# A change to a kernel

A Trainium2 kernel in raw Bass. Each change is traced through the code before it is run; then its result is given, and at the end why.

## The inputs

From the reference program:

~~~python
D_MODEL = 1024
BATCH = 1
SEQ = 256
DEPTH = 2
GRID_W = 64
CTX_LEN = 256
N_MIXERS = 3
N_MOD = 9
FFN_DIM = 2816
EPS = 1e-6
HYENA_ORDER = 2
HYENA_SHORT_K = 3
HYENA_EMB = 33
HYENA_BANDS = (HYENA_EMB - 1) // 2
HYENA_FILTER_HIDDEN = 64
HYENA_FAST_DECAY = 0.3
HYENA_SLOW_DECAY = 1.5
HYENA_DECAY_TARGET = 1e-2
SSM_INNER = 2 * D_MODEL
SSM_HEAD_DIM = 64
SSM_HEADS = SSM_INNER // SSM_HEAD_DIM
SSM_GROUPS = 8
HEADS_PER_GROUP = SSM_HEADS // SSM_GROUPS
SSM_STATE = 128
SSM_CONV_K = 3
SSM_CHUNK = 128
SSM_BC_DIM = SSM_GROUPS * SSM_STATE
SSM_CONV_DIM = SSM_INNER + 2 * SSM_BC_DIM
SSM_IN_DIM = SSM_INNER + SSM_CONV_DIM + 2 * SSM_HEADS
MLA_HEADS = 16
MLA_NOPE = 64
MLA_ROPE = 32
MLA_V = 64
MLA_Q_RANK = 768
MLA_KV_RANK = 256
MLA_QK = MLA_NOPE + MLA_ROPE
MLA_SCALE = MLA_QK ** -0.5
MLA_DOWN = MLA_Q_RANK + MLA_KV_RANK + MLA_ROPE
ROPE_AXIS = MLA_ROPE // 2
ROPE_BASE = 10000.0
Q_BLOCK = 128
N_HYENA = (DEPTH + N_MIXERS - 1) // N_MIXERS
N_MLA = DEPTH // N_MIXERS
~~~

The reference program's inputs, by name, type and shape:

~~~text
x: float32 [1, 256, 1024]
c: float32 [1, 1024]
ctx: float32 [1, 256, 1024]
c_ctx: float32 [1024]
ada_w: float32 [2, 1024, 9216]
ada_b: float32 [2, 9216]
ffn_in: float32 [2, 2, 1024, 5632]
ffn_out: float32 [2, 2, 2816, 1024]
hy_in_w: float32 [1, 1024, 3072]
hy_in_b: float32 [1, 3072]
hy_conv_w: float32 [1, 3, 3072]
hy_conv_b: float32 [1, 3072]
hy_pos_w1: float32 [1, 33, 64]
hy_pos_b1: float32 [1, 64]
hy_freq: float32 [1, 64]
hy_pos_w2: float32 [1, 64, 64]
hy_pos_b2: float32 [1, 64]
hy_pos_w3: float32 [1, 64, 4096]
hy_bias: float32 [1, 2, 1024]
hy_out_w: float32 [1, 1024, 1024]
hy_out_b: float32 [1, 1024]
mb_in_w: float32 [1, 1024, 6208]
mb_conv_w: float32 [1, 3, 4096]
mb_conv_b: float32 [1, 4096]
mb_dt_bias: float32 [1, 2, 32]
mb_A_log: float32 [1, 2, 32]
mb_D: float32 [1, 32]
mb_norm_w: float32 [1, 2048]
mb_out_w: float32 [1, 2048, 1024]
mla_w_down: float32 [0, 1024, 1056]
mla_q_norm: float32 [0, 768]
mla_w_uq: float32 [0, 768, 1536]
mla_kv_norm: float32 [0, 256]
mla_w_ukv: float32 [0, 256, 2048]
mla_w_o: float32 [0, 1024, 1024]
final_norm_w: float32 [1024]
~~~

## The kernel

This version passes the check below. Parts that the changes do not touch are left out, as marked.

~~~python
from contextlib import ExitStack, contextmanager
import concourse.bass as bass
from concourse import mybir
F32 = mybir.dt.float32
F32R = mybir.dt.float32r
ALU = mybir.AluOpType
ACT = mybir.ActivationFunctionType
AX = mybir.AxisListType
P = 128
D = 1024
DT = D // P
L = 256
NT = 2 * L
FFN = 2816
FT = FFN // P
INNER = 2048
IT = INNER // P
GROUPS = 8
HPG = 4
HEADS = GROUPS * HPG
HD = 64
CONVT = 32
# ... lines 23 to 46 left out
V_MB_CW = 288
# ... lines 48 to 57 left out
class Chain:
    def __init__(self, eng, sem):
        self.eng, self.sem, self.base, self.n = eng, sem, 0, 0
    def mark(self, ins):
        ins.then_inc(self.sem, 1)
        self.n += 1
    def sync(self):
        self.eng.wait_ge(self.sem, self.base + self.n)
# ... lines 66 to 84 left out
class Place:
    def __init__(self, plan, w=0, q=0, h=0, gate=0, conv=0, zf=0, norm=0):
        self.w, self.raw, self.q, self.h = plan["w"], plan["w"], plan["q"], plan["h"]
        self.gate, self.conv, self.zf, self.norm = plan["gate"], plan["conv"], plan["zf"], plan["norm"]
        for name, add in (("w", w), ("q", q), ("h", h), ("gate", gate),
                          ("conv", conv), ("zf", zf), ("norm", norm)):
            plan[name] += add
def build(nc, t, out, kscr, afscr, cscr):
# ... lines 93 to 125 left out
    with ExitStack() as ctx:
# ... lines 127 to 139 left out
        def sem(name):
            return ctx.enter_context(nc.semaphore(name))
        KB = 1024
# ... lines 143 to 169 left out
        xb = at("xb", [P, 2, 24, L], F32, big)
        csb = at("csb", [P, 8, L], F32, big + 48 * KB)
        zsb = at("zsb", [P, IT, L], F32, big + 56 * KB)
        ssb = at("ssb", [P, 2, INNER], F32, big + 72 * KB)
# ... lines 174 to 192 left out
        ee = [core(f"ee{i}", [2 * L]) for i in range(HPG)]
        mm_ = [core(f"mm{i}", [3 * L]) for i in range(HPG)]
        afb = [core(f"afb{i}", [2, L]) for i in range(HPG)]
        dm = [core(f"dm{i}", [2 * P]) for i in range(2)]
        mask = core("mask", [3, P])
        btok = at("btok", [P, 2, D], F32, o_w)
        dts = at("dts", [P, 8, L], F32, o_w + 12 * KB)
        tt = [sb(f"tt{i}", [NT]) for i in range(4)]
# ... lines 201 to 203 left out
        csx = tt[0:2] + pp
# ... lines 205 to 213 left out
        sel = sb("sel", [GROUPS, GROUPS])
        vecs = sb("vecs", [V_ALL])
        mods = [sb(f"mods{i}", [MODT, 2]) for i in range(2)]
        small = sb("small", [129])
        ones = sb("ones", [P])
        eps = sb("eps", [1])
        par = sb("par", [4])
# ... lines 221 to 226 stand in the diff
        bank = [banks[i // 2][:, i % 2, :] for i in range(8)]
        raw_in = [sem(f"raw_in{i}") for i in range(2)]
        w_hi = sem("w_hi")
        w_lo = sem("w_lo")
# ... lines 231 to 292 left out
        dt_v = sem("dt_v")
        dt_e = sem("dt_e")
        af_st = sem("af_st")
        tk_t = sem("tk_t")
        tk_out = sem("tk_out")
        tr_mm = sem("tr_mm")
        tr_out = sem("tr_out")
        tb_mm = sem("tb_mm")
        tb_out = sem("tb_out")
        st_mm = sem("st_mm")
        st_out = sem("st_out")
        s_mask = sem("s_mask")
        afb_in = [sem(f"afb_in{i}") for i in range(HPG)]
# ... lines 306 to 313 stand in the diff
        y_done = sem("y_done")
        g_sq = sem("g_sq")
        g_sum = sem("g_sum")
        g_rms = sem("g_rms")
        fin_p = sem("fin_p")
# ... lines 319 to 331 left out
        def _(sp):
            def load(r, src, k, n):
                slot = r % 2
                dst = raw[slot][:, 0:k * n].rearrange("p (k n) -> p k n", n=n)
                sp.dma_start(dst, src).then_inc(raw_in[slot], 16)
            def begin(pl):
                if pl.w:
                    sp.wait_ge(w_lo, pl.w)
            def stream(pl, count, src, k, n):
                sp.wait_ge(w_lo, pl.w)
                with sp.Fori(0, count // 2) as i:
                    for u in range(2):
                        sp.wait_ge(w_lo, i * 2 + (pl.w - 1 + u))
                        load(pl.raw + u, src(i, u), k, n)
            def ada_load(n, pieces):
                for i in range(2):
                    r = 2 * n + i
                    if r >= 2:
                        sp.wait_ge(ada_av, r - 1)
                    sp.dma_start(pieces[i][:], t["ada_rest"][r * P:r * P + P, :]).then_inc(ada_in[i], 16)
            def c_load(which, dst):
                sp.dma_start(dst[:], cscr[which].partition_broadcast(P)).then_inc(cb_in, 16)
            def ada_stream(pl, count, src, k, n, ada_pl, loads, pieces, every, bases):
                begin(pl)
                for j in range(count):
                    if pl.w - 1 + j > 0:
                        sp.wait_ge(w_lo, pl.w - 1 + j)
                    if pl.w == 0 and j < 2:
                        sp.wait_ge(k_used, j + 1)
                    load(pl.raw + j, src(j // 2, j % 2), k, n)
                    if j == 1:
                        if pl.w:
                            sp.wait_ge(w_used, pl.w)
                        else:
                            sp.wait_ge(fil_mm, 8)
                            sp.wait_ge(p_ready, 16)
                            sp.wait_ge(c_st, 16)
# ... lines 369 to 377 left out
            def ffn_stream(key, view_in, view_out):
                def bases_in():
                    sp.wait_ge(rms_bc, norms[key].norm + 1)
# ... lines 381 to 388 left out
            sp.dma_start(small[:], t["c_small"]).then_inc(s_cst, 16)
            for d in range(2):
                sp.dma_start(w3[64 * d:64 * d + 64, :].rearrange("p (o j) -> p o j", o=2),
                             t["hy_pos_w3"][0].rearrange("p (o e j) -> p o e j", o=2, e=2)[:, :, d, :]).then_inc(s_w3, 16)
            sp.dma_start(decay[:], t["c_decay"].rearrange("p (a n) -> p a n", a=2)).then_inc(s_w3, 16)
            sp.dma_start(dft[:, 0:1024], t["c_dft1"][:, 0:1024]).then_inc(s_dft, 16)
            sp.dma_start(dft[:, 1024:1280], t["c_dft2"]).then_inc(s_dft, 16)
            for k in range(DT):
                if k == 2:
                    sp.dma_start(hT[:], rows(t["x_t"])).then_inc(s_x, 16)
                sp.dma_start(ada_k[k][:], t["ada_first"][k * P:k * P + P, :]).then_inc(k_in[k], 16)
            def one_base(key):
                sp.wait_ge(rms_bc, norms[key].norm + 1)
# ... lines 402 to 407 left out
            for j in range(4):
                if j == 1:
                    sp.wait_ge(inv_mm, 16)
                if j >= 2:
                    sp.wait_ge(w_lo, HYOUT.w - 1 + j)
                load(HYOUT.raw + j, hyo_v[:, :, j * 256:j * 256 + 256], 8, 256)
            ffn_stream("01", ffi_v[0][1], ffo_v[0][1])
            ffn_stream("10", ffi_v[1][0], ffo_v[1][0])
            ada_stream(XB, 12, wide(mbi_v, INNER), 8, 256, ADA_XB, XB_LOADS, ada_rawx, 2, lambda: one_base("mb"))
            begin(DTP)
# ... lines 418 to 430 stand in the diff
                    sp.wait_ge(w_lo, MBOUT.w - 1 + i * 2 + u)
                    load(MBOUT.raw + u, mbo_v[:, :, ds(i * 256 + u * P, P)], 16, P)
            stream(ffn_in["11"], FT, ffn_in_src(ffi_v[1][1]), 8, 256)
            ffn_out_stream(ffn_out["11"], ffo_v[1][1])
            for k in range(DT):
                sp.wait_ge(fin_p, k + 1)
                sp.dma_start(out[k * P:k * P + P, :], ost[:, k, :]).then_inc(s_out, 16)
            sp.wait_ge(s_out, 16 * DT)
# ... lines 439 to 445 stand in the diff
                act.wait_ge(raw_in[r_slot], r_uses * 16)
                if w_free is not None and w_free > 0:
                    act.wait_ge(w_used, w_free)
                return act.activation(wh[n % 2][:, 0:cols], raw[r_slot][:, 0:cols], ACT.Copy).then_inc(w_hi, 1)
# ... lines 450 to 453 left out
            def hi_tile(q, uses, dst, src=None):
                act.wait_ge(p_ready, uses)
                act.activation(dst, src if src is not None else pp[q % 2][:, :], ACT.Copy).then_inc(p_hi, 1)
            def root(key, n=NT):
# ... lines 458 to 460 left out
                act.activation(rs[:, 0:j], bank[7][:, 0:j], ACT.Sqrt, bias=eps[:, 0:1],
                               scale=1.0 / D).then_inc(rms_done, 1)
# ... lines 463 to 474 left out
            def ffn(key, layer, k0, ada, after, n=NT):
# ... lines 476 to 482 left out
                def pair(i, last):
                    act.wait_ge(w_used, i * 2 + (pi.w + 1))
                    act.wait_ge(p_ready, i * 2 + pi.q)
                    for u in range(2):
                        act.activation(tt[u][:, 0:n], bank[u][:, 0:n], ACT.Silu).then_inc(gate_ready, 1)
# ... lines 488 to 499 left out
                def mpair(i, last):
                    for um in range(2):
                        for half in range(2):
# ... lines 503 to 505 left out
                            elif half == 0 and after is not None:
# ... lines 507 to 510 left out
            def square(pl, i, um, n):
                act.wait_ge(h_done, i * 2 + (pl.h + um + 1))
                act.wait_ge(acc_done, i * 2 + (pl.h + um - 1))
                act.activation(tt[um][:, 0:n], hT[:, i * 2 + um, 0:n], ACT.Square).then_inc(sq_done, 1)
# ... lines 515 to 526 left out
            act.activation(rs[:, 17:18], eps[:], ACT.Copy).then_inc(z_free, 3)
            act.activation(rs[:, 18:19], eps[:], ACT.Copy).then_inc(cv_silu, 2)
            for layer in range(2):
                act.wait_ge(hid_arg, layer + 1)
                act.activation(hsm[:, 1 if layer == 0 else 4, :], hsm[:, 0, :], ACT.Sin).then_inc(hid_sin, 1)
                if layer == 0:
                    act.wait_ge(s_dft, 32)
                    act.activation(dfh[:], dft[:], ACT.Copy).then_inc(dft_hi, 1)
            def squares(m0, m1):
                if m0 == 0:
                    act.wait_ge(s_x, 16)
                for m in range(m0, m1):
                    if m >= 2:
                        act.wait_ge(acc_done, m - 1)
                    act.activation(tt[m % 2][:], hT[:, m, :], ACT.Square).then_inc(sq_done, 1)
# ... lines 542 to 545 left out
            def spectra(unit, k0, k1):
                if unit > 1 and k0 == 0:
                    act.wait_ge(spec_st[unit % 2], 16)
                for kt in range(k0, k1):
                    x = unit * 5 + kt
                    act.wait_ge(spec_mm, x + 1)
                    act.activation(kst[unit % 2][:, kt, :], bank[4 + x % 2][:], ACT.Identity,
                                   scale=mask0 if kt == 2 else 1.0).then_inc(spec_out, 1)
# ... lines 554 to 574 left out
            def hy_in_pair(i, last):
                for u in range(2):
                    if i == 2 and u == 0:
# ... lines 578 to 580 left out
                        with nc.allow_non_contiguous_dma(reason="32 scalars spread over partitions"):
                            for a in range(2):
                                act.dma_start(dcol[64 * a:64 * a + 64, :], dv[a].partition_broadcast(64)).then_inc(s_par, 16)
# ... lines 584 to 587 left out
                    elif i or u:
                        next_hi(HYIN, i, u, 2)
                    act.wait_ge(w_used, i * 2 + (HYIN.w + u + 1))
                    for s in range(2):
                        m = i * 4 + (u * 2 + s)
                        act.wait_ge(hy_ready, m + 1)
                        act.activation(tt[s][:], bank[2 * u + s][:], ACT.Identity,
# ... lines 595 to 597 left out
            for conv in range(2):
                for j, b in enumerate(TURN):
                    act.wait_ge(vt_t, conv * 8 + j + 1)
                    act.activation(xh[:, b, :], bank[4 + j % 2][:], ACT.Copy).then_inc(vt_hi, 1)
            act.wait_ge(fwd_mm, 8)
            for k in range(DT):
                act.wait_ge(inv_out, 24 + k + 1)
                act.activation(xh[:, k, :], hyu[:, 8 + k, :], ACT.Copy).then_inc(y_hi, 1)
# ... lines 606 to 619 left out
            def conv_chunk(pl, i, u, split, dst, n, t0):
# ... lines 621 to 623 left out
                for s in range(2):
                    m = i * 4 + (u * 2 + s)
                    act.wait_ge(cv_silu, m + (first + 1))
                    act.activation(tt[t0 + s][:, 0:n], bank[2 * u + s][:, 0:n], ACT.Identity,
                                   bias=vecs[:, ds(m + (V_MB_CB + first), 1)],
                                   scale=vecs[:, ds(m + (V_MB_CW + CONVT + first), 1)]).then_inc(cv_in, 1)
                for s in range(2):
                    m = i * 4 + (u * 2 + s)
                    act.wait_ge(conv_free, m + (pl.conv + 1))
                    act.activation(dst(m), tt[t0 + s][:, 0:n] if n == L else
                                   tt[t0 + s][:].rearrange("p (a n) -> p a n", a=2), ACT.Silu).then_inc(cv_silu, 1)
            def xb_pair(i, last):
                for u in range(2):
                    split = lambda: (split_hi(DTP.w, 8 * P, DTP.raw % 2, DTP.raw // 2 + 1, DTP.w - 1)
                                     if last and u == 1 else next_hi(XB, i, u, 2) if i or u else None)
                    conv_chunk(XB, i, u, split, lambda m: xb[:, :, m, :], NT, 0)
# ... lines 640 to 643 left out
            act.wait_ge(dt_v, 1)
            act.activation(tt[1][64:128, :], tt[0][64:128, :], ACT.Exp, scale=-1.0).then_inc(dt_e, 1)
            act.activation(par[64:128, 2:3], par[64:128, 1:2], ACT.Exp).then_inc(dt_e, 1)
# ... lines 647 to 658 left out
                        act.activation(zsb[:, i * 4 + (u * 2 + s), :], bank[2 * u + s][:, 0:L],
                                       ACT.Silu).then_inc(z_free, 1)
            steps(act, 4, z_pair)
            act.wait_ge(dt_v, 2)
# ... lines 663 to 669 stand in the diff
                act.activation(btok[:, b // 2, (b % 2) * 512:(b % 2) * 512 + 512], bank[6 + b % 2][:],
                               ACT.Copy).then_inc(tb_out, 1)
            for g in range(GROUPS):
                act.wait_ge(st_mm, g + 1)
                act.activation(ssb[:, :, g * 256:g * 256 + 256], bank[4 + g % 2][:].rearrange("p (a n) -> p a n", a=2),
                               ACT.Copy).then_inc(st_out, 1)
            def square_y(g):
                act.wait_ge(y_done, g)
                if g > 1:
# ... lines 679 to 691 stand in the diff
                act.activation(ee[r][:, 2 * P:3 * P], afb[r][:, 1, 0:P], ACT.Exp, bias=tk[:, 1, HEADS + h:HEADS + h + 1])
                if g and r == 3:
# ... lines 694 to 699 stand in the diff
            split_hi(MBOUT.w, CW, MBOUT.raw % 2, MBOUT.raw // 2 + 1, MBOUT.w)
            act.wait_ge(g_sum, GROUPS)
            act.activation(tt[0][0:GROUPS, 0:L], bank[0][0:GROUPS, 0:L], ACT.Sqrt, bias=eps[0:GROUPS, 0:1],
                           scale=1.0 / L).then_inc(g_rms, 1)
            for g in range(GROUPS):
                hi_tile(MBN.q + g, MBN.q + g + 1, ynh[:, 2 * g:2 * g + 2, :].rearrange("p a n -> p (a n)"))
            next_hi(MBOUT, 0, 0, 2)
            def mb_pair(i, last):
                for um in range(2):
                    if not last:
                        next_hi(MBOUT, i, um, 2, ahead=2)
                    elif um == 0:
# ... lines 712 to 718 left out
        def _(dve):
            own = Chain(dve, dve_own)
            def split_lo(n_slot, count, cols, r_slot):
                dve.wait_ge(w_hi, count)
                dve.tensor_tensor(wl[n_slot][:, 0:cols], raw[r_slot][:, 0:cols],
                                  wh[n_slot][:, 0:cols].bitcast(F32), ALU.subtract).then_inc(w_lo, 1)
            def next_lo(pl, i, u, per, cols=CW):
                split_lo((pl.w + u + 1) % 2, i * per + (pl.w + u + 2), cols, (pl.raw + u + 1) % 2)
            def ada_weigh(n, pieces, c_ctx, bases, free=3):
# ... lines 728 to 740 left out
                own(dve.tensor_tensor(x, x, vecs[:, V_ADA + MODT * layer + m:V_ADA + MODT * layer + m + 2].unsqueeze(2)
                                      .to_broadcast([P, 2, 2]), ALU.add))
# ... lines 743 to 751 left out
            def norm(key, layer, k0, w, n=NT):
# ... lines 753 to 758 left out
                def second_lo():
                    dve.wait_ge(w_hi, w.w + 2)
                    dve.tensor_tensor(wl[second][:], raw[(w.raw + 1) % 2][:], wh[second][:].bitcast(F32),
                                      ALU.subtract).then_inc(w_lo, 1)
                def scaled(k):
                    for g in range(n // L):
                        tok = slice(g * L, g * L + L)
                        ins = dve.scalar_tensor_tensor(xt[:, k, tok], hT[:, k, tok], m[:, DT * (k0 + 1) + k, g:g + 1],
                                                       bank[7][:, tok], ALU.mult, ALU.mult)
                    ins.then_inc(p_ready, 1)
                def low(k):
                    dve.wait_ge(p_hi, pl.q + k + 1)
                    for g in range(n // L):
                        tok = slice(g * L, g * L + L)
                        ins = dve.scalar_tensor_tensor(xl[:, k, tok], xt[:, k, tok], m[:, DT * k0 + k, g:g + 1],
                                                       xh[:, k, tok].bitcast(F32), ALU.add, ALU.subtract)
# ... lines 775 to 781 left out
            def residual(pl, layer, k5, i, um, n, chunk_done):
                dve.wait_ge(w_used, chunk_done)
                for w in range(n // L):
                    x = hT[:, i * 2 + um, w * L:w * L + L]
                    ins = dve.scalar_tensor_tensor(x, bank[4 + um][:, w * L:w * L + L],
                                                   mods[layer][:, i * 2 + (DT * k5 + um), w:w + 1], x,
                                                   ALU.mult, ALU.add)
                ins.then_inc(h_done, 1)
            def ffn(key, layer, k0, ada, after, n=NT):
                norm(key, layer, k0, ffn_in[key], n)
                pi, po = ffn_in[key], ffn_out[key]
                def gate_lo(i):
                    for u in range(2):
                        dve.wait_ge(p_hi, i * 2 + (pi.q + u + 1))
                        dve.tensor_tensor(gl[:, i * 2 + u, 0:n], pp[(pi.q + u) % 2][:, 0:n],
                                          gh[:, i * 2 + u, 0:n].bitcast(F32), ALU.subtract).then_inc(p_lo, 1)
                def pair(i, last):
# ... lines 799 to 808 left out
                    elif i:
                        next_lo(pi, i, 1, 2)
                    dve.wait_ge(w_used, i * 2 + (pi.w + 2))
                    for u in range(2):
                        dve.wait_ge(gate_ready, i * 2 + (pi.gate + u + 1))
                        pp_free(i * 2 + (pi.q + u))
                        dve.tensor_tensor(pp[(pi.q + u) % 2][:, 0:n], tt[u][:, 0:n], bank[2 + u][:, 0:n],
# ... lines 816 to 833 left out
            def take_mods():
# ... lines 835 to 837 left out
                dve.tensor_tensor(mods[0][:, 0:2 * DT, :].rearrange("p (g s) c -> p s g c", s=4),
                                  bank[7][:].rearrange("p (s g c) -> p s g c", s=4, g=4)[:, :, :, 0:2],
                                  vecs[:, V_ADA:V_ADA + 2 * DT].rearrange("p (g s) -> p s g", s=4).unsqueeze(3)
                                  .to_broadcast([P, 4, 4, 2]), ALU.add).then_inc(mods_out, 1)
# ... lines 842 to 873 left out
            dve.tensor_tensor(dfl[:], dft[:], dfh[:].bitcast(F32), ALU.subtract).then_inc(dft_lo, 1)
            def filter_lo(q):
                dve.wait_ge(p_hi, q + 1)
                unit, j = q // 4, q % 4
                dve.tensor_tensor(fel[unit % 2][:, j % 2, j // 2, :], pp[q % 2][:],
                                  feh[unit % 2][:, j % 2, j // 2, :].bitcast(F32), ALU.subtract).then_inc(p_lo, 1)
            dve.wait_ge(s_w3, 48)
            for unit in range(4):
                cols = slice(unit % 2 * 512, unit % 2 * 512 + 512)
                for n in range(2):
# ... lines 884 to 890 left out
                    for w in range(2):
# ... lines 892 to 897 left out
                        ins = dve.tensor_tensor(pp[q % 2][:], tt[2][:], tt[3][:], ALU.subtract if w else ALU.add)
# ... lines 899 to 907 left out
            def hy_in_pair(i, last):
                for u in range(2):
# ... lines 910 to 915 left out
                    for s in range(2):
# ... lines 917 to 923 left out
                        own(dve.scalar_tensor_tensor(dst[:, :, 1:L], src[:, :, 0:L - 1], tap(0), dst[:, :, 1:L],
                                                     ALU.mult, ALU.add))
                        dve.scalar_tensor_tensor(dst[:, :, 0:L - 1], src[:, :, 1:L], tap(2), dst[:, :, 0:L - 1],
                                                 ALU.mult, ALU.add).then_inc(hy_ready, 1)
# ... lines 928 to 931 left out
            for conv in range(2):
                def turned_lo(j0):
                    for j in range(j0, j0 + 4):
                        b = TURN[j]
                        dve.wait_ge(vt_hi, conv * 8 + j + 1)
                        dve.tensor_tensor(xl[:, b, :], bank[4 + j % 2][:], xh[:, b, :].bitcast(F32),
                                          ALU.subtract).then_inc(vt_lo, 1)
                turned_lo(0)
                for unit in range(5):
# ... lines 941 to 943 left out
                    if unit < 4:
                        for n in range(4):
# ... lines 946 to 951 left out
                            w0, w1 = tt[2 * (n % 2)], tt[2 * (n % 2) + 1]
                            own.mark(dve.tensor_tensor(w0[:], bank[ft][:], ksb[:, 2 * conv + unit % 2, a, :], ALU.mult))
                            dve.tensor_tensor(w1[:], bank[2 + ft][:], ksb[:, 2 * conv + unit % 2, b_, :],
                                              ALU.mult).then_inc(cm_mul, 1)
                    if unit:
# ... lines 957 to 959 left out
                        for c in range(4):
# ... lines 961 to 965 left out
                            own(dve.scalar_tensor_tensor(src, src, vecs[:, V_HY_BIAS + 8 * conv + ch:V_HY_BIAS + 8 * conv + ch + 1],
                                                         bank[4 + c // 2][:, (c % 2) * L:(c % 2) * L + L], ALU.mult, ALU.add))
# ... lines 968 to 970 left out
            for j in range(5):
                if j < 4:
                    split_lo((HYOUT.w + j) % 2, HYOUT.w + j + 1, CW, (HYOUT.raw + j) % 2)
                if j:
                    for um in range(2):
                        m = (j - 1) * 2 + um
                        dve.wait_ge(w_used, HYOUT.w + j)
                        for w in range(2):
                            own.mark(dve.tensor_scalar(
                                tt[2 + um][:, w * L:w * L + L], bank[4 - (j - 1) % 2 * 2 + um][:, w * L:w * L + L],
                                vecs[:, V_HY_OUT_B + m:V_HY_OUT_B + m + 1], mods[0][:, 5 * DT + m, w:w + 1],
                                ALU.add, ALU.mult))
                        own.sync()
                        dve.tensor_tensor(hT[:, m, :], hT[:, m, :], tt[2 + um][:], ALU.add).then_inc(h_done, 1)
# ... lines 985 to 988 left out
            def taps(pl, i, u, s, n, t0):
# ... lines 990 to 992 left out
                dst = tt[t0 + s][:, 0:n].rearrange("p (a n) -> p a n", n=L)
                tap = lambda w: vecs[:, ds(m + (V_MB_CW + CONVT * w + first), 1)]
                dve.wait_ge(cv_in, m + (first + 1))
                own(dve.scalar_tensor_tensor(dst[:, :, 1:L], src[:, :, 0:L - 1], tap(0), dst[:, :, 1:L],
                                             ALU.mult, ALU.add))
                dve.scalar_tensor_tensor(dst[:, :, 0:L - 1], src[:, :, 1:L], tap(2), dst[:, :, 0:L - 1],
                                         ALU.mult, ALU.add).then_inc(conv_free, 1)
            def xb_pair(i, last):
                for u in range(2):
                    if last and u == 1:
                        open_lo(DTP, 8 * P)
                    elif i or u:
# ... lines 1005 to 1013 left out
            v, av, e, w = pp[0][hp, :], tt[0][hp, :], tt[1][hp, :], rs[hp, :]
# ... lines 1015 to 1017 left out
            own(dve.tensor_scalar(v, bank[4][hp, :], par[hp, 0:1], None, ALU.add))
            dve.scalar_tensor_tensor(av, v, -1.0, v, ALU.mult, ALU.max).then_inc(dt_v, 1)
            own(dve.tensor_scalar(v, v, 0.0, None, ALU.max))
            dve.wait_ge(dt_e, 2)
            own(dve.tensor_scalar(w, e, 2.0, None, ALU.add))
# ... lines 1023 to 1032 left out
            z, z2, s_ = tt[0][hp, :], tt[1][hp, :], rs[hp, :]
# ... lines 1034 to 1036 left out
            for c in (13, 11, 9, 7, 5, 3):
                own(dve.scalar_tensor_tensor(s_, s_, 1.0 / c, z2, ALU.add, ALU.mult))
            own(dve.scalar_tensor_tensor(s_, s_, 1.0, z, ALU.add, ALU.mult))
            dt = pp[1][hp, :]
            own(dve.scalar_tensor_tensor(dt, s_, 2.0, v, ALU.mult, ALU.add))
            da = pp[0][hp, :]
            own(dve.tensor_scalar(da, dt, par[hp, 2:3], -1.0, ALU.mult, ALU.mult))
            own(dve.memset(tt[0][hp, 0:L], 1.0))
            cs = rs[hp, :]
            for seg in range(2):
                own.mark(dve.tensor_tensor_scan(cs[:, seg * L:seg * L + L], tt[0][hp, 0:L],
                                                da[:, seg * L:seg * L + L], 0.0, ALU.mult, ALU.add))
# ... lines 1049 to 1057 left out
            own.mark(dve.tensor_scalar(dts[f, 0, :], rs[f, lat], -1.0, None, ALU.mult))
            own.mark(dve.scalar_tensor_tensor(dts[b, 0, :], rs[b, lat], rs[b, L - 1:L], pp[0][b, lat],
                                              ALU.subtract, ALU.subtract))
            own.mark(dve.tensor_copy(dts[hp, 1, :], pp[1][hp, lat]))
            own.mark(dve.tensor_scalar(dts[f, 3, :], rs[f, cx], rs[f, NT - 1:NT], -1.0, ALU.subtract, ALU.mult))
            dve.tensor_tensor(dts[b, 3, :], rs[b, cx], pp[0][b, cx], ALU.subtract).then_inc(dt_v, 1)
            own.sync()
            dve.tensor_scalar(dts[hp, 5, :], dts[hp, 0, :], -1.0, None, ALU.mult).then_inc(dt_v, 1)
            dve.wait_ge(dt_e, 3)
            dve.tensor_tensor(dts[hp, 2, :], dts[hp, 4, :], pp[1][hp, cx], ALU.mult).then_inc(dt_v, 1)
# ... lines 1068 to 1074 stand in the diff
                    if x0:
                        dve.wait_ge(st_mm, 2 * c + 2)
                    dve.wait_ge(tr_mm, x0 + b8 + 1)
                    for d in range(2):
                        ins = dve.tensor_tensor(
                            xtok[:, d, T, c * 512:c * 512 + 512].rearrange("p (h w) -> p h w", w=HD),
                            bank[(x0 + b8) % 4][:].rearrange("p (h w) -> p h w", w=HD),
                            tk[:, row + T, 32 * d + 8 * c:32 * d + 8 * c + 8].unsqueeze(2).to_broadcast([P, 8, HD]),
# ... lines 1083 to 1090 left out
                dve.tensor_tensor(edge.rearrange("p (a n) -> p a n", n=P), edges, mask[:, 1:3, :], ALU.mult)
                dve.tensor_copy(cb[:, P:3 * P], bank[6][:, P:3 * P]).then_inc(cb_out, 1)
            def exponents(h):
                g, r = h // HPG, h % HPG
                af, d_ = afb[r], dm[h % 2]
# ... lines 1096 to 1103 stand in the diff
                dve.wait_ge(cb_out, g + 1)
                dve.wait_ge(e_done, h + 1)
                if g:
                    dve.wait_ge(head_mm, h - 3)
                dve.tensor_tensor(mm_[r][:, 0:512], ee[r][:], bank[1 + g % 2][:], ALU.mult)
                dve.tensor_tensor(mm_[r][:, 512:768].rearrange("p (a n) -> p a n", n=P),
                                  ee[r][:].rearrange("p (a n) -> p a n", n=P)[:, 0:4:3, :],
                                  bank[3][:, g % 2 * L:g % 2 * L + L].rearrange("p (a n) -> p a n", n=P),
                                  ALU.mult).then_inc(m_done, 1)
            def gate_y(g):
# ... lines 1114 to 1129 stand in the diff
            b_dot_c(0)
            for h in range(HEADS):
                products(h)
                if h + 2 < HEADS:
                    exponents(h + 2)
                g, r = h // HPG, h % HPG
                if r == 1 and g:
                    gate_y(g)
                if r == 2 and g + 1 < GROUPS:
                    b_dot_c(g + 1)
            gate_y(GROUPS)
            open_lo(MBOUT)
            dve.wait_ge(g_rms, 1)
            dve.reciprocal(tt[0][0:GROUPS, 0:L], tt[0][0:GROUPS, 0:L]).then_inc(g_rec, 1)
            for g in range(GROUPS):
# ... lines 1145 to 1147 left out
                for mt in range(2):
                    m = 2 * g + mt
                    ins = dve.scalar_tensor_tensor(pp[q % 2][:, mt * L:mt * L + L], zsb[:, m, :],
# ... lines 1151 to 1168 left out
        def _(pool):
            def lo_tile(q, uses, dst, hi):
                pool.wait_ge(p_hi, uses)
                n = dst.shape[-1]
                pool.tensor_tensor(dst, pp[q % 2][:, 0:n], hi.bitcast(F32), ALU.subtract).then_inc(p_lo, 1)
# ... lines 1174 to 1178 left out
            def add_square(pl, i, um, n):
                pool.wait_ge(sq_done, i * 2 + (pl.h + um + 1))
                pool.wait_ge(acc_done, i * 2 + (pl.h + um))
                pool.tensor_tensor(acc[:, 0:n], acc[:, 0:n], tt[um][:, 0:n], ALU.add).then_inc(acc_done, 1)
            def add_squares(pl, zeroed, n=NT):
                pool.wait_ge(acc_zero, zeroed)
                if pl.h == 0:
                    for i in range(DT // 2):
                        for um in range(2 if i < DT // 2 - 1 else 1):
# ... lines 1188 to 1190 left out
                            pool.tensor_tensor(acc[:, 0:n], acc[:, 0:n], tt[um][:, 0:n], ALU.add).then_inc(acc_done, 1)
# ... lines 1192 to 1204 left out
            for x in range(8):
                if x > 1:
                    pool.wait_ge(inv_mm, 2 * x - 2)
                for n in range(4):
                    pool.wait_ge(cm_mul, x * 4 + n + 1)
                    pool.tensor_tensor(prod[x % 2][:, n, :], tt[2 * (n % 2)][:], tt[2 * (n % 2) + 1][:],
                                       ALU.subtract if n < 2 else ALU.add).then_inc(y_sum, 1)
            for k in range(DT):
                pool.wait_ge(y_hi, k + 1)
                pool.tensor_tensor(xl[:, k, :], hyu[:, 8 + k, :], xh[:, k, :].bitcast(F32), ALU.subtract).then_inc(y_lo, 1)
            add_squares(HYOUT, 3)
            ffn("01", 4)
# ... lines 1217 to 1225 stand in the diff
                lo_tile(MBN.q + g, MBN.q + g + 1, ynl[:, 2 * g:2 * g + 2, :].rearrange("p a n -> p (a n)"),
                        ynh[:, 2 * g:2 * g + 2, :].rearrange("p a n -> p (a n)"))
            add_squares(MBOUT, 6, L)
            ffn("11", 7, n=L)
        @block.tensor
        def _(pe):
# ... lines 1232 to 1236 left out
            def norm_sums(key, n=NT):
# ... lines 1238 to 1243 left out
                for j in range(cols):
                    ins = pe.matmul(bank[7][:, j:j + 1], tt[1][:, j * P:j * P + P], ones[:, 0:1], start=False, stop=j == cols - 1)
# ... lines 1246 to 1248 left out
            def norm_spread(key, n=NT):
# ... lines 1250 to 1252 left out
                for j in range(cols):
                    ins = pe.transpose(bank[7][:, j * P:j * P + P], rs[:, j:j + 1].to_broadcast([P, P]), ident)
# ... lines 1255 to 1401 left out
            for conv in range(2):
# ... lines 1403 to 1407 left out
                def turn_block(x, b, j):
                    if j >= 2:
                        pe.wait_ge(vt_lo, x - 1)
                    for c in range(4):
                        ins = pe.transpose(bank[4 + j % 2][:, c * P:c * P + P],
                                           hyu[:, (0 if conv else 16) + (b % 2) * 4 + c, (b // 2) * P:(b // 2) * P + P], ident)
# ... lines 1414 to 1447 left out
            for j in range(4):
# ... lines 1449 to 1451 left out
                elif j > 1:
# ... lines 1453 to 1479 left out
            for b in range(4):
                if b >= 2:
                    pe.wait_ge(tb_out, b - 1)
                for c in range(4):
                    m = IT + (b % 2) * 4 + c
                    ins = pe.transpose(bank[6 + b % 2][:, c * P:c * P + P], xb[:, 1, m, (b // 2) * P:(b // 2) * P + P], ident)
                ins.then_inc(tb_mm, 1)
            def turn_x(x0_, seg, c4):
                for T in range(2):
# ... lines 1489 to 1491 left out
                    for c in range(4):
                        ins = pe.transpose(bank[x % 4][:, c * P:c * P + P],
                                           xb[:, seg, c4 * 4 + c, T * P:T * P + P], ident)
                    ins.then_inc(tr_mm, 1)
# ... lines 1496 to 1505 left out
            pe.wait_ge(dt_v, 4)
            pe.wait_ge(tb_out, 4)
            for j in range(6):
                ins = pe.transpose(bank[7][:, 64 * j:64 * j + 64], dts[64:128, j // 2, (j % 2) * P:(j % 2) * P + P],
# ... lines 1510 to 1519 left out
            pe.wait_ge(st_out, GROUPS)
            pe.wait_ge(tk_out, 1)
            def b_dot_c(g):
                if g:
                    pe.wait_ge(cb_out, g)
                for T in range(2):
                    ins = pe.matmul(bank[6][:, T * L:T * L + L], xb[:, 0, IT + g, T * P:T * P + P], csb[:, g, :],
                                    start=True, stop=True)
                ins.then_inc(cb_mm, 1)
            def sum_squares(g):
                pe.wait_ge(g_sq, g + 1)
                for mt in range(2):
                    ins = pe.matmul(bank[0][0:GROUPS, 0:L], sel[:, g, :], tt[2][:, mt * L:mt * L + L],
                                    start=g == 0 and mt == 0, stop=g == GROUPS - 1 and mt == 1)
                ins.then_inc(g_sum, 1)
            b_dot_c(0)
            for g in range(GROUPS):
                if g >= 2:
                    pe.wait_ge(y_done, g - 1)
                for p in range(HPG // 2):
                    pair = []
                    for r in (2 * p, 2 * p + 1):
# ... lines 1542 to 1551 stand in the diff
                    for r, hc, y in pair:
                        pe.matmul(y[:, 0:P], xtok[:, 1, 0, hc], mm_[r][:, 512:640], start=False, stop=False)
                    for r, hc, y in pair:
                        pe.matmul(y[:, P:L], xtok[:, 0, 1, hc], mm_[r][:, 640:768], start=False, stop=False)
                    for r, hc, y in pair:
                        pe.matmul(y, xtok[:, 1, 1, hc], mm_[r][:, 256:512], start=False, stop=True).then_inc(head_mm, 1)
                    if p == 0 and g + 1 < GROUPS:
# ... lines 1559 to 1561 left out
            sum_squares(GROUPS - 2)
            sum_squares(GROUPS - 1)
            pe.wait_ge(g_rec, 1)
            for g in range(GROUPS):
                if g >= 3:
                    pe.wait_ge(p_ready, MBN.q + g - 2)
                pe.matmul(bank[1 + g % 3][:, 0:L], ident[0:GROUPS, g:g + 1].to_broadcast([GROUPS, P]),
                          tt[0][0:GROUPS, 0:L], start=True, stop=True).then_inc(g_bc, 1)
# ... lines 1570 to 1635 left out
def kernel(**inputs):
# ... lines 1637 to 1642 left out
    given.update(_constants())
    given.update(_layouts(inputs))
    for name, a in given.items():
        arrays[f"in_{name}"] = a
# ... lines 1647 to 1653 stand in the diff
    return _np.ascontiguousarray(r.results[0]["out_0"].T)[None]
~~~

## The check

Each version is built for the chip and then run in the instruction-level simulator with its race detector on. The run must end, and the outputs must be finite and agree with the reference within bounds. A version can fail by a data race, a semaphore race, a deadlock, NaN or inf, wrong values, a read of memory that it has not written, or a refusal by the build. The simulator fills memory that was never written with NaN and refuses most reads of bytes that still belong to an earlier tile.

## Change 1, to the kernel above

~~~diff
--- before.py
+++ after.py
@@ -221,6 +221,7 @@
         dcol = sb("dcol", [IT])
         tk = sb("tk", [6, 64])
         tkd = sb("tkd", [2, HEADS])
+        tkd_out = sem("tkd_out")
         ident = small[:, 0:P]
         mask0 = small[:, P:P + 1]
         banks = [ctx.enter_context(nc.psum_tensor(f"banks{i}", [P, 2, 512], F32)) for i in range(4)]
@@ -306,8 +307,11 @@
         cb_mm = sem("cb_mm")
         cb_out = sem("cb_out")
         d_done = sem("d_done")
+        d_done1 = sem("d_done1")
         e_done = sem("e_done")
-        ex_done = sem("ex_done")
+        cs_in = [sem(f"cs_in{r}") for r in range(HPG)]
+        cs_used = sem("cs_used")
+        dx_done = sem("dx_done")
         cs_done = sem("cs_done")
         m_done = sem("m_done")
         head_mm = sem("head_mm")
@@ -418,13 +422,20 @@
             load(DTP.raw, mbi_v[:, :, MB_IN - P:MB_IN], 8, P)
             stream(CP, 4, wide(mbi_v, INNER + 3072), 8, 256)
             stream(ZP, 8, wide(mbi_v, 0), 8, 256)
-            sp.wait_ge(af_st, 32)
+            sp.wait_ge(af_st, 64)
             for g in range(GROUPS):
                 for r in range(HPG):
                     if g:
                         sp.wait_ge(d_done, g * HPG + r - 3)
+                        sp.wait_ge(d_done1, g * HPG + r - 3)
                         sp.wait_ge(e_done, g * HPG + r - 3)
-                    sp.dma_start(afb[r][:], afscr[g * HPG + r].partition_broadcast(P)).then_inc(afb_in[r], 16)
+                    sp.dma_start(afb[r][:], afscr[0, g * HPG + r].partition_broadcast(P)).then_inc(afb_in[r], 16)
+                    if g:
+                        sp.wait_ge(cs_used, 2 * g - 1 + r // 2)
+                    elif r == 0:
+                        sp.wait_ge(dt_v, 4)
+                    sp.dma_start(csx[r][:].rearrange("p (a n) -> p a n", a=2),
+                                 afscr[1, g * HPG + r].partition_broadcast(P)).then_inc(cs_in[r], 16)
             begin(MBOUT)
             with sp.Fori(0, DT // 2) as i:
                 for u in range(2):
@@ -439,7 +450,7 @@
             sp.wait_ge(c_st, 16)
             for i in range(2):
                 sp.wait_ge(spec_st[i], 32)
-            sp.wait_ge(af_st, 32)
+            sp.wait_ge(af_st, 64)
         @block.scalar
         def _(act):
             def split_hi(n, cols, r_slot, r_uses, w_free):
@@ -663,7 +674,11 @@
             act.activation(dts[64:128, 4, :], dts[64:128, 3, :], ACT.Exp).then_inc(dt_e, 1)
             act.wait_ge(dt_v, 3)
             for d in range(2):
-                act.dma_start(afscr[:, d, :], dts[64 + 32 * d:96 + 32 * d, 5, :]).then_inc(af_st, 16)
+                act.dma_start(afscr[0, :, d, :], dts[64 + 32 * d:96 + 32 * d, 5, :]).then_inc(af_st, 16)
+            act.activation(dts[64:128, 6, :], dts[64:128, 5, :], ACT.Exp).then_inc(dt_e, 1)
+            act.wait_ge(dt_e, 4)
+            for d in range(2):
+                act.dma_start(afscr[1, :, d, :], dts[64 + 32 * d:96 + 32 * d, 6, :]).then_inc(af_st, 16)
             act.dma_start(mask[:].rearrange("p a n -> p (a n)"), t["c_mask"]).then_inc(s_mask, 16)
             for b in range(4):
                 act.wait_ge(tb_mm, b + 1)
@@ -679,13 +694,17 @@
                     act.wait_ge(g_sum, g - 1)
                 act.activation(tt[2][:], zsb[:, g * 2 - 2:g * 2, :].rearrange("p a n -> p (a n)"),
                                ACT.Square).then_inc(g_sq, 1)
+            def d_x(g):
+                for m in (2 * g, 2 * g + 1):
+                    act.activation(xb[:, 0, m, :], xb[:, 0, m, :], ACT.Copy, scale=dcol[:, m:m + 1]).then_inc(dx_done, 1)
+            act.wait_ge(tr_mm, 16)
+            d_x(0)
             for h in range(HEADS):
                 g, r = h // HPG, h % HPG
                 d_ = dm[h % 2]
+                if r == 1 and g + 1 < GROUPS:
+                    d_x(g + 1)
                 act.wait_ge(afb_in[r], 16 * g + 16)
-                if g:
-                    act.wait_ge(head_mm, h - 3)
-                act.activation(csx[r][:], afb[r][:].rearrange("p a n -> p (a n)"), ACT.Exp).then_inc(ex_done, 1)
                 if g:
                     act.wait_ge(m_done, h - 3)
                 act.activation(ee[r][:, P:2 * P], afb[r][:, 0, P:L], ACT.Exp, bias=tk[:, 0, h:h + 1])
@@ -694,6 +713,7 @@
                     square_y(g)
                 act.wait_ge(d_done, h + 1)
                 act.activation(ee[r][:, 0:P], d_[:, 0:P], ACT.Exp, bias=tk[:, 0, HEADS + h:HEADS + h + 1])
+                act.wait_ge(d_done1, h + 1)
                 act.activation(ee[r][:, 3 * P:4 * P], d_[:, P:2 * P], ACT.Exp,
                                bias=tk[:, 1, HEADS + h:HEADS + h + 1]).then_inc(e_done, 1)
             square_y(GROUPS)
@@ -1068,7 +1088,7 @@
             dve.wait_ge(tk_t, 1)
             dve.tensor_copy(tk[:].rearrange("p a n -> p (a n)"), bank[7][:, 0:384]).then_inc(tk_out, 1)
             dve.wait_ge(tk_out, 1)
-            own.mark(dve.tensor_tensor(tkd[:], tk[:, 0:2, 0:HEADS], tk[:, 0:2, HEADS:2 * HEADS], ALU.subtract))
+            dve.tensor_tensor(tkd[:], tk[:, 0:2, 0:HEADS], tk[:, 0:2, HEADS:2 * HEADS], ALU.subtract).then_inc(tkd_out, 1)
             def token_major(x0, row):
                 for b8 in range(8):
                     c, T = b8 // 2, b8 % 2
@@ -1096,8 +1116,7 @@
                 dve.wait_ge(afb_in[r], 16 * g + 16)
                 if h >= 2:
                     dve.wait_ge(e_done, h - 1)
-                dve.scalar_tensor_tensor(d_[:, 0:P], af[:, 0, 0:P], tkd[:, 0, h:h + 1], af[:, 1, 0:P], ALU.add, ALU.min)
-                dve.scalar_tensor_tensor(d_[:, P:2 * P], af[:, 0, P:L], tkd[:, 1, h:h + 1], af[:, 1, P:L],
+                dve.scalar_tensor_tensor(d_[:, 0:P], af[:, 0, 0:P], tkd[:, 0, h:h + 1], af[:, 1, 0:P],
                                          ALU.add, ALU.min).then_inc(d_done, 1)
             def products(h):
                 g, r = h // HPG, h % HPG
@@ -1114,16 +1133,12 @@
                 dve.wait_ge(head_mm, g * HPG)
                 if g > 1:
                     dve.wait_ge(y_done, g - 1)
-                for mt in range(2):
-                    m = g * 2 + (mt - 2)
-                    own.mark(dve.scalar_tensor_tensor(tt[3][:, mt * L:mt * L + L], xb[:, 0, m, :], dcol[:, m:m + 1],
-                                                      bank[4 + (g - 1) % 2][:, mt * L:mt * L + L], ALU.mult, ALU.add))
-                own.sync()
                 zz = zsb[:, g * 2 - 2:g * 2, :]
-                dve.tensor_tensor(zz, zz, tt[3][:].rearrange("p (a n) -> p a n", a=2), ALU.mult).then_inc(y_done, 1)
+                dve.tensor_tensor(zz, zz, bank[4 + (g - 1) % 2][:].rearrange("p (a n) -> p a n", a=2),
+                                  ALU.mult).then_inc(y_done, 1)
             token_major(0, 4)
             dve.wait_ge(s_mask, 16)
-            own.sync()
+            dve.wait_ge(tkd_out, 1)
             exponents(0)
             exponents(1)
             token_major(8, 2)
@@ -1217,9 +1232,22 @@
             ffn("10", 5)
             clear("mb", 2 * ADA_XB.end)
             pool.wait_ge(s_set, 1)
+            def exponent(h):
+                g, r = h // HPG, h % HPG
+                af, d_ = afb[r], dm[h % 2]
+                pool.wait_ge(afb_in[r], 16 * g + 16)
+                if h >= 2:
+                    pool.wait_ge(e_done, h - 1)
+                pool.scalar_tensor_tensor(d_[:, P:2 * P], af[:, 0, P:L], tkd[:, 1, h:h + 1], af[:, 1, P:L],
+                                          ALU.add, ALU.min).then_inc(d_done1, 1)
+            pool.wait_ge(tkd_out, 1)
+            exponent(0)
+            exponent(1)
             for h in range(HEADS):
+                if 2 <= h + 1 < HEADS:
+                    exponent(h + 1)
                 g, r = h // HPG, h % HPG
-                pool.wait_ge(ex_done, h + 1)
+                pool.wait_ge(cs_in[r], 16 * g + 16)
                 cs = csx[r][:].rearrange("p (d n) -> p d n", d=2)
                 pool.tensor_tensor(cs, cs, csb[:, g, :].unsqueeze(1).to_broadcast([P, 2, L]), ALU.mult).then_inc(cs_done, 1)
             for g in range(GROUPS):
@@ -1542,10 +1570,14 @@
                         h = g * HPG + r
                         pair.append((r, slice(h * HD, h * HD + HD),
                                      bank[4 + g % 2][r % 2 * HD:r % 2 * HD + HD, p * L:p * L + L]))
+                    m = 2 * g + p
+                    pe.wait_ge(dx_done, m + 1)
+                    pe.matmul(bank[4 + g % 2][:, p * L:p * L + L], ident, xb[:, 0, m, :], start=True, stop=False)
                     pe.wait_ge(cs_done, g * HPG + 2 * p + 2)
                     for d in range(2):
                         for r, hc, y in pair:
-                            pe.matmul(y, ssb[:, d, hc], csx[r][:, d * L:d * L + L], start=d == 0, stop=False)
+                            ins = pe.matmul(y, ssb[:, d, hc], csx[r][:, d * L:d * L + L], start=False, stop=False)
+                    ins.then_inc(cs_used, 1)
                     pe.wait_ge(m_done, g * HPG + 2 * p + 2)
                     for r, hc, y in pair:
                         pe.matmul(y, xtok[:, 0, 0, hc], mm_[r][:, 0:256], start=False, stop=False)
@@ -1647,7 +1679,7 @@
         args[name] = nc.dram_tensor(f"in_{name}", a.shape, mybir.dt.from_np(a.dtype), kind="ExternalInput").ap()
     out = nc.dram_tensor("out_0", (D, L), F32, kind="ExternalOutput").ap()
     kscr = nc.dram_tensor("filter_spectra", (P, 4, 5, 512), F32, kind="Internal").ap()
-    afscr = nc.dram_tensor("decays", (HEADS, 2, L), F32, kind="Internal").ap()
+    afscr = nc.dram_tensor("decays", (2, HEADS, 2, L), F32, kind="Internal").ap()
     cscr = nc.dram_tensor("silu_c", (2, D), F32, kind="Internal").ap()
     build(nc, args, out, kscr, afscr, cscr)
     r = _run(nc, [arrays], core_ids=[0])
~~~

### Trace

1. The hunks in order.
- Semaphores `tkd_out`, `d_done1`, `cs_in[0..3]`, `cs_used`, `dx_done` appear and `ex_done` goes: net +7.
- SP waits `af_st` for 64 and, per head, also DMAs `afscr[1, h]` into `csx[r]` (`tt[0]`, `tt[1]`, `pp[0]`, `pp[1]`). The final `af_st` wait becomes 64.
- ACT writes `dts` row 6 = Exp(row 5) and stores both rows. ACT gains `d_x`, scaling `xb[:, 0, m, :]` in place by `dcol`, and loses the `csx` Exp with its `head_mm` wait. It gains a `d_done1` wait.
- DVE counts `tkd` on `tkd_out`, keeps only the first half of `dm`, and `gate_y` multiplies straight from bank 4 or 5.
- Pool gets the second half of `dm`, and `cs_in` in place of `ex_done`.
- PE starts each pair with `ident` times `xb[:, 0, m, :]`, then accumulates, and increments `cs_used`.
- `afscr` becomes `(2, HEADS, 2, L)`.

2. Decay stores. `dt_e` increments come from ACT: tt[1] Exp 1, par Exp 2, row 4 Exp 3, row 6 Exp 4. `act.wait_ge(dt_e, 4)` therefore means row 6 is complete before its DMA. DVE waits for 2 and 3 are unaffected. Row 6 is inside `[P, 8, L]`; PE transposes `j // 2` = rows 0 to 2 only. Row 5 is ready by `dt_v` 3. The four stores give 4 x 16 = 64, and every printed wait asks for the full 64, so a partial DMA count cannot satisfy it.

3. Shapes. `afscr[1, :, d, :]` is 32 x 256, as is `dts[64+32d:96+32d, 6, :]`. `afscr[1, h]` broadcast is `[P, 2, 256]`, and `csx[r]` split by `a=2` matches. Exp before the broadcast gives the same numbers as Exp after it.

4. Are the four `csx` buffers free at the first DMA? SP waits `dt_v` 4 at g = 0, r = 0. The increments are: `av` 1, `dts[b, 3]` 2, row 5 3, row 2 4. The last reader of `pp[1]` is the row 2 product, which makes the fourth. `pp[0]` is last read for `dts[b, 3]` (count 2), and the marked reads precede `own.sync()`. `tt[0]` and `tt[1]` serve the scan and the series, earlier on DVE. ACT's convolution reads of `tt` precede the row 4 Exp on its strict FIFO, which gives `dt_e` 3 and through it `dt_v` 4. Later, `square_y` uses `tt[2]`, and the final `tt[0]` Sqrt waits `g_sum` 8. The first write is covered.

5. Reload of `csx`. PE increments `cs_used` once per pair. For g = 1, r = 0, 1 need 1 and r = 2, 3 need 2; group 0's pairs give 1 and 2. For g = 7, r = 3 needs 14, which is pair 1 of group 6. The increment sits on the last of the four matmuls reading that pair's `csx`, and matmuls complete in program order. Pool waits `cs_in[r]` for 16g + 16; the next DMA on it follows `cs_used`, hence `cs_done`, hence Pool's wait. No count mixing.

6. Reload of `afb`. Head h waits h - 3 on `d_done`, `d_done1` and `e_done`, meaning head h - 4 was read by DVE, Pool and ACT. All three had passed their `afb_in[r]` wait by then.

7. `dm`. DVE writes 0:P, Pool writes P:2P, each after `e_done` h - 1, so after head h - 2 was read. ACT reads the halves after `d_done` h + 1 and `d_done1` h + 1, and its single `e_done` follows both. Pool computes exponents 0 and 1 first; at h = 1 it makes 2, at h = 30 it makes 31, and h = 31 makes none. All 32 once.
`tkd` is guarded by `tkd_out` on both engines. Dropping one mark drops `n` too, so `Chain` stays consistent.
Could Pool's earlier write meet an older user of the core area? `tkd_out` follows `tk_t`, and PE waited `dt_v` 4, which follows ACT's z steps. The placement of `dm` is left out.

8. Is the Pool instruction legal? `scalar_tensor_tensor` has SBUF operands only (`afb`, `tkd`, `dm`), so the PSUM ban is not touched. The Trainium skill does not say whether this opcode is accepted on GpSimd. No printed line refuses it; this remains a residue.

9. `d_x`. Its reader to protect is the transpose of `xb[:, seg, ...]`. Sixteen `tr_mm` increments cover both segments, and ACT waits 16 first. `b_dot_c` reads indices `IT + g`, outside 0 to 15. The old reader in `gate_y` is removed, so D is applied once. m runs 0, 1 before the loop, 2, 3 at h = 1, and 14, 15 at h = 25; `dx_done` ends at 16 and PE asks m + 1.
Is `dcol` loaded before ACT reads it? Its wait is in left-out lines; the old DVE `gate_y` read it without a local wait. ACT's later path passes through `dt_v` and `tr_mm`, though the exact `s_par` wait is unseen.

10. PSUM bits. At p = 0 the identity matmul with `start=True` clears the whole bank on all four quadrants and sets columns 0:256. All pair matmuls then add with `start=False` onto set bits, in both 64-partition halves. Does p = 1's `start=True` harm pair 0? The Trainium skill's PSUM page states that first_mm clears bits over the full 2 KiB bank but leaves data. Pair 0 has issued its last matmul, `stop=True`, before pair 1 opens, and nothing adds to it again. Both halves of each pair receive a `stop=True`. Output is `[128, 256]` fp32, 1 KiB within a bank, and both operands are F32.

11. Bank reuse and `gate_y`. PE at g = 2 waits `y_done` 1, meaning bank 4 of group 0 was read; at g = 7 it waits 6, group 5 in bank 5. Groups 0 and 1 follow `st_out` 8. DVE waits `head_mm` 4g before reading. It has one PSUM input and one SBUF input, with matching `[P, 2, 256]` shapes. The removed `own.sync()` guarded only `tt[3]`, which is no longer written.

12. Can the new waits close a cycle? Pool at h = 3 first needs `exponent(4)`: `afb_in[0]` 32 and `e_done` 3. SP reaches that load after csx 3 of group 0, with `d_done`, `d_done1` and `e_done` at 1. ACT heads 0 to 2 need only exponents already made. Pool then multiplies csx 3, PE finishes pair 1, and SP proceeds.
Middle: Pool at h = 4g + 2 needs afb for 4g + 3, behind csx 4g + 2, which needs `cs_used` 2g. That needs `cs_done` 4g (finished), `m_done` 4g - 2 and `dx_done` 2g, from ACT at group g - 2.
DVE's `exponents(h + 2)` is no tighter: at h = 4g it needs csx 4g + 1, so `cs_used` 2g - 1.
Last: `exponent(31)` needs `e_done` 30, which ACT reaches without Pool's product 30. At the start, `tr_mm` 16 needs DVE's `exponents(0)` and `(1)`, which need SP and `tkd_out`, not an ACT head. Left-out lines 1510-1519 hold PE's exact interleaving.

13. `csb` for Pool: ACT finished it before the z steps, so before `dt_v` 4 and the first `cs_in`. Moving from `ex_done` to `cs_in` loses no order.

14. Weighing. No printed path leads to a fault. The riskiest new access is SP's DMA into `tt`/`pp`, closed by `sp.wait_ge(dt_v, 4)` and `cs_used`. The second is the full-height `start=True`, closed by pair 0 being complete. Residual doubts are the Pool opcode and the unseen `s_par` wait. The forecast is a pass.

Verdict before the run: it passes the check (chance of passing: 77 in 100).

### Result

The version was refused by the build.

~~~text
ValueError: I-6552: Engine Pool is invalid for TensorScalarPtr instruction. Must be DVE. A scalar_tensor_tensor runs only on the Vector engine (DVE), and the compiler refuses the program. Use nc.vector.scalar_tensor_tensor
  line 1684, in kernel: build(nc, args, out, kscr, afscr, cscr)
  line 1183, in build: @block.gpsimd
  line 1244, in _: exponent(0)
  line 1241, in exponent: pool.scalar_tensor_tensor(d_[:, P:2 * P], af[:, 0, P:L], tkd[:, 1, h:h + 1], af[:, 1, P:L],
~~~

## Trying a fix

The build refuses `TensorScalarPtr` on Pool and says it must be DVE. Its call chain goes from `exponent(0)` at line 1244 to the call at line 1241, `pool.scalar_tensor_tensor(d_[:, P:2 * P], ...)`, which the change added; nothing had run yet. Step 8 only left the opcode open as a doubt, and its operand check could not settle it. The repair must form `min(af0 + tkd, af1)` with instructions that Pool takes. The kernel already runs `pool.tensor_tensor`, also with a broadcast input, so an add with `tkd` broadcast along the row and then a `min` keep the work on Pool. The second reads what the first wrote, so a count `d_sum` stands between them. Every other printed Pool compute call is a `tensor_tensor`. Going back to DVE would undo the move to Pool.

~~~diff
--- before.py
+++ after.py
@@ -309,4 +309,5 @@
         d_done = sem("d_done")
         d_done1 = sem("d_done1")
+        d_sum = sem("d_sum")
         e_done = sem("e_done")
         cs_in = [sem(f"cs_in{r}") for r in range(HPG)]
@@ -1239,6 +1240,8 @@
                 if h >= 2:
                     pool.wait_ge(e_done, h - 1)
-                pool.scalar_tensor_tensor(d_[:, P:2 * P], af[:, 0, P:L], tkd[:, 1, h:h + 1], af[:, 1, P:L],
-                                          ALU.add, ALU.min).then_inc(d_done1, 1)
+                pool.tensor_tensor(d_[:, P:2 * P], af[:, 0, P:L], tkd[:, 1, h:h + 1].to_broadcast([P, P]),
+                                   ALU.add).then_inc(d_sum, 1)
+                pool.wait_ge(d_sum, h + 1)
+                pool.tensor_tensor(d_[:, P:2 * P], d_[:, P:2 * P], af[:, 1, P:L], ALU.min).then_inc(d_done1, 1)
             pool.wait_ge(tkd_out, 1)
             exponent(0)
~~~

Both operations are now `tensor_tensor` over [128, 128] SBUF operands, in the same order of add and minimum. `d_sum` reaches h + 1 by Pool's own add, so the wait cannot block, and `d_done1` still counts one per head after the final value. One more semaphore is taken. The remaining risks are that no printed Pool call uses `ALU.min`, and that the refusal hid a later fault; a pass is likelier than not. Chance of passing: 74 in 100.

The patched version was refused by the build.

~~~text
AssertionError: tensor_tensor on nc.gpsimd: min with in0 dt.float32, in1 dt.float32 and out dt.float32 has no Pool-engine datapath: with a floating-point out the Pool engine runs only pow, or add, subtract and mult on floating-point inputs (neuron-cc: NCC_IBIR766 "the Pool engine only supports pow/add/subtract/mult for float TensorTensor", or NCC_IXCG966 / NCC_IXCG083 when in0 is a 32- or 64-bit integer); use nc.vector.tensor_tensor
  line 1687, in kernel: build(nc, args, out, kscr, afscr, cscr)
  line 1184, in build: @block.gpsimd
  line 1247, in _: exponent(0)
  line 1245, in exponent: pool.tensor_tensor(d_[:, P:2 * P], d_[:, P:2 * P], af[:, 1, P:L], ALU.min).then_inc(d_done1, 1)
~~~

### A second try, on top of the first

The first refusal is gone: `TensorScalarPtr` on Pool is not named again, and the add at that place got past the check. The patch fell short, because the `min` after it is refused in its turn. The message gives in0, in1 and out as float32 and allows Pool only pow, add, subtract and mult; line 1245, reached from `exponent(0)` at line 1247, is that `min`. A minimum of two tensors is the very work the change gave Pool, so it must run on DVE. An add left on Pool would only put one more handover before the same DVE instruction. The repair therefore gives the second half back to DVE's `exponents`, as one `scalar_tensor_tensor` that still counts `d_done1`, and drops Pool's `exponent` and `d_sum`. The change's other parts stay.

~~~diff
--- before.py
+++ after.py
@@ -309,5 +309,4 @@
         d_done = sem("d_done")
         d_done1 = sem("d_done1")
-        d_sum = sem("d_sum")
         e_done = sem("e_done")
         cs_in = [sem(f"cs_in{r}") for r in range(HPG)]
@@ -1119,5 +1118,7 @@
                     dve.wait_ge(e_done, h - 1)
                 dve.scalar_tensor_tensor(d_[:, 0:P], af[:, 0, 0:P], tkd[:, 0, h:h + 1], af[:, 1, 0:P],
-                                         ALU.add, ALU.min).then_inc(d_done, 1)
+                                          ALU.add, ALU.min).then_inc(d_done, 1)
+                dve.scalar_tensor_tensor(d_[:, P:2 * P], af[:, 0, P:L], tkd[:, 1, h:h + 1], af[:, 1, P:L],
+                                         ALU.add, ALU.min).then_inc(d_done1, 1)
             def products(h):
                 g, r = h // HPG, h % HPG
@@ -1234,20 +1235,5 @@
             clear("mb", 2 * ADA_XB.end)
             pool.wait_ge(s_set, 1)
-            def exponent(h):
-                g, r = h // HPG, h % HPG
-                af, d_ = afb[r], dm[h % 2]
-                pool.wait_ge(afb_in[r], 16 * g + 16)
-                if h >= 2:
-                    pool.wait_ge(e_done, h - 1)
-                pool.tensor_tensor(d_[:, P:2 * P], af[:, 0, P:L], tkd[:, 1, h:h + 1].to_broadcast([P, P]),
-                                   ALU.add).then_inc(d_sum, 1)
-                pool.wait_ge(d_sum, h + 1)
-                pool.tensor_tensor(d_[:, P:2 * P], d_[:, P:2 * P], af[:, 1, P:L], ALU.min).then_inc(d_done1, 1)
-            pool.wait_ge(tkd_out, 1)
-            exponent(0)
-            exponent(1)
             for h in range(HEADS):
-                if 2 <= h + 1 < HEADS:
-                    exponent(h + 1)
                 g, r = h // HPG, h % HPG
                 pool.wait_ge(cs_in[r], 16 * g + 16)
~~~

DVE runs this very opcode in the version that passed. `exponents` already waits for `afb_in`, for `e_done` and, before the first call, for `tkd_out`, so both halves of `dm` are covered and `d_done1` still reaches 32. Pool now waits only for `cs_in`, which removes edges from the wait graph. What remains is a fault hidden behind the two refusals, likeliest in the DMA into `csx` over left-out users of `tt` and `pp`. Chance of passing: 80 in 100.

The patched version passed the check.

The run found no fault in the parts of the change that the patch keeps; the patched version was not run on a chip. The patch cures the fault but gives up Pool's share of `dm`, so both halves run in turn on DVE. "so it must run on DVE" is too strong: the message bars this `min` from Pool and advises `nc.vector.tensor_tensor`, but does not say that no other instructions could form the minimum. The first try's "The repair must form `min(af0 + tkd, af1)` with instructions that Pool takes" was too strong as well, since the patch that passed forms it on DVE. "Pool now waits only for `cs_in`" fits that loop; `lo_tile` still waits for `p_hi`.

## Why change 1 failed

The deciding rule comes from the first message: an opcode belongs to certain engines, whatever memory its operands lie in. The Trainium skill keeps GpSimd out of PSUM, which these SBUF operands respect, but that does not settle the opcode. Before the change DVE computed both halves, so the rule was met.

The second run adds a rule: an opcode that Pool takes can still be refused for its operation and dtypes. The float add is allowed and the float minimum is not.

On a chip. The build refuses this version, so no program exists and nothing reaches a chip.

The trace in hindsight. Step 8 reached the right place and left it open: "No printed line refuses it; this remains a residue." Step 14 then wrote "No printed path leads to a fault", which is false, since the added Pool call is itself refused. It forecast a pass, so the absence of a refusal was counted as permission.

The printed code gave a warning. Every compute instruction printed in Pool's block before the change is `pool.tensor_tensor`, with add, subtract or mult, while `scalar_tensor_tensor` appears many times, always as `dve.`. The change was therefore the first printed use on Pool of this opcode, and of `ALU.min` too. That pattern does not prove either rule, which takes knowledge of the builder, but it made this call the riskiest new item. Step 14 named the DMA into `tt`/`pp` instead.

The patched version keeps that DMA, `cs_used` and the identity matmul, and it passed, which agrees with steps 4, 5 and 10.

To carry over. When a change moves an instruction to another engine, check that the engine accepts the opcode, and the operation on those dtypes, as well as the operands' memory. A `scalar_tensor_tensor` is accepted only on the Vector engine, and a float `tensor_tensor` with `min` is refused on Pool, so moving either there fails the build.
